# A change to a kernel

A Trainium2 kernel in Tile for eight cores. Each change is traced through the code before it is run; then its result is given, and at the end why.

## The inputs

From the reference program:

~~~python
D_MODEL = 1024
BATCH = 1
SEQ = 2048
DEPTH = 1
HEAD_DIM = 64
GLA_WIDTH = 3 * D_MODEL // 8
HGRN_WIDTH = 3 * D_MODEL // 8
MLSTM_WIDTH = D_MODEL - GLA_WIDTH - HGRN_WIDTH
GLA_HEADS = GLA_WIDTH // HEAD_DIM
GLA_DK = HEAD_DIM // 2
GLA_GATE_RANK = 16
GLA_GATE_TAU = 16.0
HGRN_HEADS = HGRN_WIDTH // HEAD_DIM
HGRN_DK = HEAD_DIM
MLSTM_HEADS = MLSTM_WIDTH // HEAD_DIM
MLSTM_CONV = 4
D_FF = 4 * D_MODEL
CHUNK = 64
EPS = 1e-6
IN_SPLITS = (GLA_HEADS * GLA_DK, GLA_HEADS * GLA_DK, GLA_WIDTH, GLA_GATE_RANK, GLA_WIDTH,
             HGRN_HEADS * HGRN_DK, HGRN_HEADS * HGRN_DK, HGRN_WIDTH, HGRN_WIDTH,
             2 * MLSTM_WIDTH, MLSTM_WIDTH, MLSTM_HEADS, MLSTM_HEADS, MLSTM_WIDTH)
D_IN = sum(IN_SPLITS)
IN_OFFSETS = tuple(int(o) for o in np.cumsum(IN_SPLITS)[:-1])
kernel_name = 'hybrid_gla_hgrn2_mlstm_adaln_trunk'
_first_inputs = setup_float32
_narrow_inputs = setup_float32
~~~

The reference program's inputs, by name, type and shape, before any split over the cores:

~~~text
x: bfloat16 [1, 2048, 1024]
c: bfloat16 [1, 1024]
w_ada: bfloat16 [1, 1024, 6144]
b_ada: bfloat16 [1, 6144]
norm_mix: bfloat16 [1, 1024]
norm_mlp: bfloat16 [1, 1024]
w_in: bfloat16 [1, 1024, 3736]
gla_w_gate: bfloat16 [1, 16, 192]
gla_b_gate: bfloat16 [1, 192]
gla_norm: bfloat16 [1, 64]
hgrn_lb_logits: bfloat16 [1, 384]
hgrn_norm: bfloat16 [1, 64]
mlstm_conv: bfloat16 [1, 4, 512]
mlstm_gate_b: bfloat16 [1, 8]
mlstm_norm: bfloat16 [1, 256]
w_out: bfloat16 [1, 1024, 1024]
w_ff1: bfloat16 [1, 1024, 4096]
w_ff2: bfloat16 [1, 4096, 1024]
final_norm: bfloat16 [1024]
~~~

## The kernel

This version passes the check below. Parts that the changes do not touch are left out, as marked.

~~~python
import ml_dtypes
import numpy as np
from concourse import bass, mybir
A = mybir.AluOpType
AF = mybir.ActivationFunctionType
AX = mybir.AxisListType
BF = mybir.dt.bfloat16
F32 = mybir.dt.float32
U16 = mybir.dt.uint16
NCORE = 8
T = 256
EPS = 1e-6
PAYW = 514
PIECES = ((0, 2), (64, 2), (128, 4), (160, 4), (192, 4), (224, 4))
BFN = ml_dtypes.bfloat16
def input_shard_spec():
    ax = ("core_a", "core_b", "hbm")
    return {"w_ada": (None, ax, None), "c": (None, ax)}
def _tables():
    p = np.arange(128)
    ident = np.eye(128, dtype=np.float32)
    ii = np.arange(32)[None, :]
    jj = (p % 32)[:, None]
    lv = [jj == ii]
    for l in range(5):
        B = 1 << l
# ... lines 27 to 50 left out
def kernel(tc, ins, outs):
    nc = tc.nc
    V, S, G, PE = nc.vector, nc.scalar, nc.gpsimd, nc.tensor
# ... lines 54 to 60 left out
    pairs_t = nc.inline_tensor(pairs_np)
    groups = [list(range(8))]
    def link(a, b, cls):
        tc.add_manual_dep(a.ins, b.ins.name, mybir.DependencyInfo(cls, mybir.DependencyReason.DATA), reason="order")
    def dep(a, b):
        link(a, b, mybir.DependencyClass.Sync)
    def order(a, b):
        link(a, b, mybir.DependencyClass.NoSync)
    phase = [None, []]
    def act(*a, **k):
        i = S.activation(*a, **k)
        if phase[0] is not None:
            order(i, phase[0])
        phase[1].append(i)
        return i
    def table(name):
        t = S.preload_act_table_set(name)
        for i in phase[1]:
            order(t, i)
        phase[0], phase[1] = t, []
    loads = []
    def wload(dst, src, after=None):
        i = nc.sync.dma_start(out=dst, in_=src)
        if len(loads) >= 3:
            dep(i, loads[-3])
        if after is not None:
            dep(i, after)
        loads.append(i)
        return i
    with tc.sbuf_pool(name="wts", bufs=10) as wp, tc.sbuf_pool(name="per", bufs=1) as per, \
            tc.psum_pool(name="psz", bufs=4) as pz, tc.psum_pool(name="pss", bufs=1) as pss:
        def zt(shape=(128, 512), dt=F32):
            return pz.tile(list(shape), dt, name="z", tag="z")
        def st(g, shape=(128, 2, 512), dt=F32):
            return pss.tile(list(shape), dt, name=f"sc{g}", tag=f"sc{g}")
        def wtile(cols):
            return wp.tile([128, 8, cols], BF, name="w", tag="w")
        cb = per.tile([128, 1], BF, name="cb")
        idb = per.tile([128, 128], BF, name="idb")
        R0 = per.tile([64, 128], BF, name="R0")
        R1 = per.tile([16, 128], BF, name="R1")
        big = per.tile([128, 324], BF, name="big")
        small = per.tile([4, 388], F32, name="small")
        negb = per.tile([68, 512], BF, name="negb")
        cm = per.tile([128, 24], F32, name="cm")
        wgp = per.tile([17, 6, 64], BF, name="wgp")
        gb0 = per.tile([4, 2], BF, name="gb0")
        wg = per.tile([128, 8, 96], BF, name="wg")
        xtm = per.tile([128, 2, 1024], BF, name="xtm")
        nc.sync.dma_start(out=cb[:], in_=ins["c"][0, :].rearrange("(p o) -> p o", o=1))
        S.dma_start(out=idb[:], in_=id_t[:, :])
        table("natural_log_exp_and_others")
        V.memset(wgp[:], 0.0)
        V.memset(wg[:], 0.0)
        ada1 = wtile(256)
        ada1f = ada1[:].rearrange("p k f -> p (k f)")
        nc.sync.dma_start(out=ada1f, in_=ins["w_ada"][0, :, 0:2048])
        pid = nc.sync.partition_id()
        early = tc.sbuf_pool(name="early", bufs=1)
        ep = early.__enter__()
        xh = ep.tile([3, 1024], BF, name="xh")
        xsrc = ins["x"][0, bass.ds(pid * T, T), :].rearrange("(a p) f -> p a f", p=128)
        nc.sync.dma_start(out=xtm[:, 0, :], in_=xsrc[:, 0, :])
        nc.sync.dma_start(out=xtm[:, 1, :], in_=xsrc[:, 1, :])
        prev = (pid + 7) % 8
        nc.sync.dma_start(out=xh[:], in_=ins["x"][0, :, :].rearrange("(c r) f -> c r f", r=T)[bass.ds(prev, 1), T - 3:T, :].rearrange("o r f -> (o r) f"))
        S.dma_start(out=R0[0:48, :], in_=ins["b_ada"][0, :].rearrange("(a f) -> a f", f=128))
        w_in = ins["w_in"][0, :, :].rearrange("(k p) f -> p k f", p=128)
        nc.sync.dma_start(out=R0[48:56, :], in_=ins["norm_mix"][0, :].rearrange("(a f) -> a f", f=128))
        nc.sync.dma_start(out=R0[56:64, :], in_=ins["norm_mlp"][0, :].rearrange("(a f) -> a f", f=128))
        onesb = per.tile([128, 128], BF, name="onesb")
        onesf = per.tile([128, 256], F32, name="onesf")
        epst = per.tile([128, 1], F32, name="epst")
        G.memset(onesb[:], 1.0)
        G.memset(onesf[:], 1.0)
        V.memset(epst[:], EPS)
        gl = per.tile([17, T], BF, name="gl")
        GT = per.tile([96, T], F32, name="GT")
        Lh = per.tile([68, T], BF, name="Lh")
        acc = [per.tile([128, 2, 6, 32], BF, name=f"acc{g}") for g in range(2)]
        V.memset(gl[:], 1.0)
        V.memset(GT[:], 0.0)
        V.memset(Lh[:], 0.0)
        for g in range(2):
            V.memset(acc[g][:], 0.0)
        ST = [per.tile([128, 2, 6, 128], BF, name=f"ST{g}") for g in range(2)]
        for g in range(2):
            G.memset(ST[g][:], 0.0)
        Q0 = per.tile([128, 3, T], BF, name="q0", tag="q0")
        K0 = per.tile([128, 3, T], BF, name="k0", tag="k0")
        sgc = per.tile([128, 1], F32, name="sgc")
        cond = per.tile([128, 1], BF, name="cond")
        V.tensor_scalar(sgc[:], cb[:], -80.0, None, A.max)
        sgc_i = act(sgc[:], sgc[:], AF.Exp, scale=-1.0)
        V.tensor_scalar(sgc[:], sgc[:], 1.0, None, A.add)
        V.reciprocal(sgc[:], sgc[:])
        cond_i = V.tensor_tensor(cond[:], cb[:], sgc[:], A.mult)
        for t in (Q0, K0):
            order(V.memset(t[:], 0.0), cond_i)
        def modpart(w, n, nm):
            p = zt()
            for u in range(n):
                mm_i = PE.matmul(p[:, u:u + 1], w[:, u * 128:(u + 1) * 128], cond[:], start=True, stop=True, skip_group_check=True)
            ml = per.tile([128, n], F32, name=nm + "l")
            mg = per.tile([128, 8, n], F32, name=nm + "g")
            fin = V.tensor_copy(ml[:], p[:, 0:n])
            with tc.collective(replica_groups=groups, shared_outs=[mg[:]], sems=1) as cc:
                (rs,) = cc.sems
                inc = cc.remote_dma_broadcast_einops(mg[:], ml[:], remote_sem=rs, repeat="R p f -> S p R f")
                cc.wait_inc(rs, inc, acquire=[mg[:]])
            return mg, fin, mm_i
        mg1, mod1, mod1m = modpart(ada1f, 16, "m1")
        def wcols(a, b, after=None):
            t = wtile(b - a)
            wload(t[:, 0:4, :], w_in[:, 0:4, a:b], after)
            wload(t[:, 4:8, :], w_in[:, 4:8, a:b], after)
            return t
        nc.sync.dma_start(out=R1[:], in_=ins["mlstm_conv"][0, :, :].rearrange("t (a f) -> (t a) f", f=128))
        w_gqk = wtile(384)
        wload(w_gqk[:, 0:4, :], w_in[:, 0:4, 0:384], mod1)
        nc.sync.dma_start(out=wg[:, :, 0:16], in_=w_in[:, :, 768:784])
        nc.sync.dma_start(out=wg[:, :, 32:36], in_=w_in[:, :, 3472:3476])
        nc.sync.dma_start(out=wg[:, :, 64:68], in_=w_in[:, :, 3476:3480])
        wload(w_gqk[:, 4:8, :], w_in[:, 4:8, 0:384])
        nc.sync.dma_start(out=wgp[0:16, :, 0:32], in_=ins["gla_w_gate"][0, :, :].rearrange("r (h f) -> r h f", f=32))
        nc.sync.dma_start(out=wgp[16:17, :, 0:32], in_=ins["gla_b_gate"][0:1, :].rearrange("o (h f) -> o h f", f=32))
        nc.sync.dma_start(out=gb0[:], in_=ins["mlstm_gate_b"][0, :].rearrange("(s h) -> h s", h=4))
        nc.sync.dma_start(out=big[:], in_=big_t[:, :])
        w_hf = wcols(1552, 1936)
        w_hq = wcols(1168, 1552)
        nc.sync.dma_start(out=small[:], in_=small_t[:, :])
        nc.sync.dma_start(out=negb[:], in_=neg_t[:, :])
        nc.sync.dma_start(out=cm[:], in_=core_t[bass.ds(pid, 1), :, :].rearrange("o p f -> (o p) f"))
        ada2 = wp.tile([128, 8, 512], BF, name="w", tag="w")
        ada2f = ada2[:].rearrange("p k f -> p (k f)")
        wload(ada2f[:, 0:2048], ins["w_ada"][0, :, 2048:4096])
        wload(ada2f[:, 2048:4096], ins["w_ada"][0, :, 4096:6144])
        w_mqk = wcols(2704, 3216)
        w_gv = wcols(384, 768)
        w_hi = wcols(1936, 2320)
        w_m = wcols(3216, 3736)
        w_gg = wcols(784, 1168)
        w_ho = wcols(2320, 2704)
        col0p = zt((128, 1024), BF)
        PE.transpose(col0p[:, 0:64], R0[:], idb[0:64, 0:64])
        col0 = per.tile([128, 64], F32, name="col0")
        V.tensor_copy(col0[:], col0p[:, 0:64])
        col1p = zt((128, 1024), BF)
        PE.transpose(col1p[:, 0:16], R1[:], idb[0:16, 0:16])
        col1 = per.tile([128, 16], F32, name="col1")
        col1_i = V.tensor_copy(col1[:], col1p[:, 0:16])
        c_conv = 0
        warm = st(1)
        for i in range(20):
            i = PE.matmul(warm[:, i % 2, 0:128], idb[:], idb[:], start=True, stop=True, skip_group_check=True)
            order(i, mod1m)
        W = 260
        hT = per.tile([128, 8, W], BF, name="hT", tag="hT")
        V.memset(hT[:, :, 0:1], 0.0)
        ssh = ep.tile([3, 1], F32, name="ssh")
        jk = ep.tile([128, 1024], BF, name="jk")
        jk2 = ep.tile([128, 1024], BF, name="jk2")
        jkh = ep.tile([3, 1024], BF, name="jkh")
        xs = ep.tile([128, 2, 1024], BF, name="xs")
        xhs = ep.tile([3, 1024], BF, name="xhs")
        xsum = [ep.tile([128, 2], F32, name=f"xsum{a}") for a in range(2)]
        for a in range(2):
            order(S.activation(jk[:, a * 512:a * 512 + 512], xtm[:, a, 0:512], AF.Square, accum_out=xsum[a][:, 0:1]), sgc_i)
            order(V.scalar_tensor_tensor(jk2[:, a * 512:a * 512 + 512], xtm[:, a, 512:1024], 1.0, xtm[:, a, 512:1024], A.mult, A.mult, accum_out=xsum[a][:, 1:2]), cond_i)
            V.tensor_tensor(xsum[a][:, 0:1], xsum[a][:, 0:1], xsum[a][:, 1:2], A.add)
        tpx = [zt((128, 4, 256), BF), st(0, (128, 4, 256), BF), zt((128, 4, 256), BF)]
        slot = [(0, 0), (0, 1), (0, 2), (0, 3), (1, 0), (2, 0), (2, 1), (2, 2)]
        for a in range(2):
            act(xsum[a][:, 0:1], xsum[a][:, 0:1], AF.Ln, scale=1.0 / 1024, bias=epst[:])
            xe_i = act(xsum[a][:, 0:1], xsum[a][:, 0:1], AF.Exp, scale=-0.5)
            V.tensor_scalar(xs[:, a, :], xtm[:, a, :], xsum[a][:, 0:1], None, A.mult)
            for k in range(8):
                PE.transpose(tpx[slot[k][0]][:, slot[k][1], a * 128:(a + 1) * 128], xs[:, a, k * 128:(k + 1) * 128], idb[:])
        mod1s = per.tile([128, 16], F32, name="mod1s")
        V.tensor_reduce(mod1s[:], mg1[:].rearrange("p r u -> p u r"), AX.X, A.add)
        V.tensor_tensor(mod1s[:], mod1s[:], col0[:, 0:16], A.add)
        sh1 = mod1s[:, 0:8]
        gs1 = per.tile([128, 8], F32, name="gs1")
        gs1_i = V.scalar_tensor_tensor(gs1[:], mod1s[:, 8:16], 1.0, col0[:, 48:56], A.add, A.mult)
        order(col1_i, gs1_i)
        for k in range(8):
            if k < 5:
                last_hT = V.tensor_scalar(hT[:, k, 4:260], tpx[slot[k][0]][:, slot[k][1], :], gs1[:, k:k + 1], sh1[:, k:k + 1], A.mult, A.add)
            else:
                S.activation(hT[:, k, 4:260], tpx[2][:, slot[k][1], :], AF.Identity, scale=gs1[:, k:k + 1], bias=sh1[:, k:k + 1])
        idf = per.tile([128, 128], F32, name="idf")
        V.tensor_copy(idf[:], idb[:])
        lvm = per.tile([128, 6, 32], U16, name="lvm")
        lv_i = V.tensor_copy(lvm[:], big[:, 0:192].rearrange("p (a b) -> p a b", b=32))
        caus = big[:, 192:320]
        oneh = per.tile([128, 4], F32, name="oneh")
        order(lv_i, last_hT)
        on_i = V.tensor_copy(oneh[:], big[:, 320:324])
        order(on_i, last_hT)
        order(S.activation(jkh[:], xh[:], AF.Square, accum_out=ssh[:]), xe_i)
        act(ssh[:], ssh[:], AF.Ln, scale=1.0 / 1024, bias=epst[0:3, :])
        act(ssh[:], ssh[:], AF.Exp, scale=-0.5)
# ... lines 263 to 266 left out
        hh0 = ep.tile([128, 8, 3], F32, name="hh0")
        V.tensor_tensor(hh0[:], tph[:, :, 0:3], gs1[:].unsqueeze(2).to_broadcast([128, 8, 3]), A.mult)
        V.tensor_tensor(hT[:, :, 1:4], hh0[:], sh1.unsqueeze(2).to_broadcast([128, 8, 3]), A.add)
        early.__exit__(None, None, None)
        mid = tc.sbuf_pool(name="mid", bufs=1, reuse_waits="tile")
        mp = mid.__enter__()
        Q = [Q0, mp.tile([128, 3, T], BF, name="q1", tag="q1")]
        K = [K0, mp.tile([128, 3, T], BF, name="k1", tag="k1")]
        F = [mp.tile([128, 3, T], F32, name=f"f{g}", tag=f"f{g}") for g in range(2)]
        Fb = [mp.tile([128, 3, T], BF, name=f"fb{g}", tag=f"fb{g}") for g in range(2)]
        S01 = [None, None]
        pay32 = mp.tile([128, PAYW // 2], F32, name="pay")
        scal = mp.tile([128, 16], F32, name="scal")
        gb = mp.tile([4, 2], F32, name="gb")
        V.tensor_copy(gb[:], gb0[:])
        V.memset(scal[:], 0.0)
        def perm(x):
            return x.rearrange("p (w c) -> p c w", c=8)
        def nat(x):
            return x.rearrange("p (c w) -> p c w", c=8)
        def zchan(ps, w, c0, m, n0=4, n=T, after=None):
            for k in range(8):
                i = PE.matmul(ps, w[:, k, c0:c0 + m], hT[:, k, n0:n0 + n], start=(k == 0), stop=(k == 7))
                if k == 0 and after is not None:
                    order(i, after)
            return i
        pg = zt()
        pg_i = zchan(pg[0:68, 0:T], wg, 0, 68)
        gl_i = S.activation(gl[0:16, :], pg[0:16, 0:T], AF.Copy)
        mi4 = mp.tile([4, T], F32, name="mi4", tag="mi4")
        mf4 = mp.tile([4, T], F32, name="mf4", tag="mf4")
        l4 = mp.tile([4, T], F32, name="l4", tag="l4")
        m4 = mp.tile([4, T], F32, name="m4", tag="m4")
        b4 = mp.tile([4, T], F32, name="b4", tag="b4")
        V.tensor_scalar(mf4[:], pg[64:68, 0:T], gb[:, 1:2], None, A.add)
        V.tensor_scalar(mi4[:], pg[32:36, 0:T], gb[:, 0:1], None, A.add)
        ga = mp.tile([128, 3, T], F32, name="ga", tag="ga")
        u = st(0)
        uf = u[:].rearrange("p b f -> p (b f)")
        for i in range(3):
            PE.matmul(uf[:, i * T:(i + 1) * T], wgp[:].rearrange("r h f -> r (h f)")[:, i * 128:(i + 1) * 128], gl[:], start=True, stop=True, skip_group_check=True)
        gaf = ga[:].rearrange("p t f -> p (t f)")
        def gqk(b, prev):
            p = zt()
            zchan(p[:, 0:T], w_gqk, b * 128, 128, after=pg_i)
            for j in range(4):
                c = b * 128 + j * 32
                h = c % 192 // 32
                src, r = p[j * 32:j * 32 + 32, 0:T], slice(h % 2 * 64, h % 2 * 64 + 32)
                dst = perm((Q if c < 192 else K)[0][r, h // 2, :])
                sc = 32.0 ** -0.5 if c < 192 else 1.0
                if b == 1:
                    i = S.activation(dst, nat(src), AF.Copy, scale=sc)
                else:
                    i = V.tensor_scalar(dst, nat(src), sc, None, A.mult)
                if prev is not None:
                    order(i, prev)
            return i
        gx = [S.activation(gaf, uf[:, 0:3 * T], AF.Abs)]
        q_i = gqk(0, None)
        gx.append(act(ga[:], ga[:], AF.Exp, scale=-1.0))
        gx.append(act(ga[:], ga[:], AF.Ln, bias=1.0))
        f_i = V.scalar_tensor_tensor(gaf, uf[:, 0:3 * T], 0.0, gaf, A.min, A.subtract)
        order(f_i, q_i)
        gx.append(gqk(1, gx[-1]))
        k_i = gqk(2, f_i)
        for x in (Fb, F):
            fexp = act(x[0][:].rearrange("p t (w c) -> p t c w", c=8), ga[:].rearrange("p t (c w) -> p t c w", c=8), AF.Exp, scale=1.0 / 16)
            order(fexp, gx[-1])
            gx.append(fexp)
        order(S.activation(l4[:], mf4[:], AF.Abs), fexp)
        act(l4[:], l4[:], AF.Exp, scale=-1.0)
        act(l4[:], l4[:], AF.Ln, bias=1.0)
        Tl, Tb, steps, tlast = {}, {}, {}, {}
        turn = [0]
        def st2():
            turn[0] ^= 1
            return st(turn[0])
        def blk(x, g, t, r, c):
            return perm(x[g][r, t, :])[:, c, :]
        def tchain(g):
            t32, tb = F[g], Fb[g]
            Tl[g], Tb[g] = [], []
            for l in range(8):
                Tl[g].append(t32)
                Tb[g].append(tb)
                n = 8 * (16 >> l) if l < 5 else T >> (l + 1)
                tn = mp.tile([128, 3, n], F32, name=f"T{g}{l}")
                if l < 5:
                    tv = t32[:].rearrange("p t (n s c) -> p (t n) s c", s=2, c=8)
                    tlast[g] = G.tensor_tensor(tn[:].rearrange("p t (n c) -> p (t n) c", c=8), tv[:, :, 0], tv[:, :, 1], A.mult)
                else:
                    tv = t32[:].rearrange("p t (n s) -> p (t n) s", s=2)
                    tlast[g] = G.tensor_tensor(tn[:].rearrange("p t n -> p (t n)"), tv[:, :, 0], tv[:, :, 1], A.mult)
                t32 = tn
                if l < 4:
                    tb = mp.tile([128, 3, n], BF, name=f"Tb{g}{l}")
                    S.activation(tb[:], tn[:], AF.Copy)
            Tl[g].append(t32)
        def unit32(g, lvl):
            u = st2()
            for t in range(3):
                for a in range(2):
                    for c in range(4):
                        for par in range(2):
                            r = slice(par * 64, par * 64 + 64)
                            x = (t * 2 + a) * 32
                            PE.matmul(u[c * 32:c * 32 + 32, par, x:x + 32], blk(K, g, t, r, a * 4 + c), blk(Q, g, t, r, a * 4 + c),
                                      start=True, stop=True, skip_group_check=True, tile_position=(par * 64, c * 32))
            return lambda: V.copy_predicated(acc[g][:], lvm[:, lvl:lvl + 1, :].unsqueeze(1).to_broadcast([128, 2, 6, 32]),
                                             u[:, :, 0:192].rearrange("p b (x i) -> p b x i", i=32))
        def advance(g, l):
            q, k, t32 = Q[g], K[g], Tl[g][l]
            B = 1 << l
            if l < 5:
                n = 16 // B
                v = lambda x: x[:].rearrange("p t (n s b c) -> p (t n) s b c", s=2, b=B, c=8)
                tb = Tb[g][l][:].rearrange("p t (n s c) -> p (t n) s c", s=2, c=8)
                sh = [128, 3 * n, B, 8]
                if l < 4:
                    V.tensor_tensor(v(q)[:, :, 1], v(q)[:, :, 1], tb[:, :, 0].unsqueeze(2).to_broadcast(sh), A.mult)
                    steps[g, l] = V.tensor_tensor(v(k)[:, :, 0], v(k)[:, :, 0], tb[:, :, 1].unsqueeze(2).to_broadcast(sh), A.mult)
                else:
                    qn = mp.tile([128, 3, T], BF, name=f"qn{g}")
                    kn = mp.tile([128, 3, T], BF, name=f"kn{g}")
                    w = lambda x: x[:].rearrange("p t (c s b) -> p t s b c", s=2, b=16)
                    V.tensor_tensor(w(qn)[:, :, 1], v(q)[:, :, 1], tb[:, :, 0].unsqueeze(2).to_broadcast(sh), A.mult)
                    steps[g, l] = V.tensor_tensor(w(kn)[:, :, 0], v(k)[:, :, 0], tb[:, :, 1].unsqueeze(2).to_broadcast(sh), A.mult)
                    S.activation(w(qn)[:, :, 0], v(q)[:, :, 0], AF.Copy)
                    S.activation(w(kn)[:, :, 1], v(k)[:, :, 1], AF.Copy)
                    Q[g], K[g] = qn, kn
            else:
                sh = [128, 3 * (T // (2 * B)), B]
                v = lambda x: x[:].rearrange("p t (n s b) -> p (t n) s b", s=2, b=B)
                tv = t32[:].rearrange("p t (n s) -> p (t n) s", s=2)
                V.tensor_tensor(v(q)[:, :, 1], v(q)[:, :, 1], tv[:, :, 0:1].to_broadcast(sh), A.mult)
                steps[g, l] = V.tensor_tensor(v(k)[:, :, 0], v(k)[:, :, 0], tv[:, :, 1:2].to_broadcast(sh), A.mult)
        def tree(g, room):
            fin = unit32(g, 0)
            fill(room)
            V.tensor_tensor(Q[g][:], Q[g][:], Fb[g][:], A.mult)
            fin()
            yield
            for l in range(8):
                if l < 5:
                    fin = unit32(g, l + 1)
                elif l == 5:
                    u = st2()
                    for t in range(3):
                        for a in range(2):
                            for c in range(2):
                                for par in range(2):
                                    r = slice(par * 64, par * 64 + 64)
                                    x = (t * 2 + a) * 32
                                    PE.matmul(u[c * 64:c * 64 + 32, par, x:x + 32], K[g][r, t, a * 128 + c * 64:a * 128 + c * 64 + 32], Q[g][r, t, a * 128 + c * 64 + 32:a * 128 + c * 64 + 64],
                                              start=True, stop=True, skip_group_check=True, tile_position=(par * 64, c * 64))
                    def fin(u=u):
                        for c in range(2):
                            S.activation(ST[g][c * 64:c * 64 + 32, :, :, c * 64 + 32:c * 64 + 64],
                                         u[c * 64:c * 64 + 32, :, 0:192].rearrange("p b (x i) -> p b x i", i=32), AF.Copy)
                        for c in range(4):
                            r = slice(c * 32, c * 32 + 32)
                            G.tensor_copy(ST[g][r, :, :, c * 32:c * 32 + 32], acc[g][r])
                elif l == 6:
                    u = st2()
                    for t in range(3):
                        for a in range(2):
                            for par in range(2):
                                r = slice(par * 64, par * 64 + 64)
                                x = (t * 2 + a) * 64
                                PE.matmul(u[0:64, par, x:x + 64], K[g][r, t, a * 128:a * 128 + 64], Q[g][r, t, a * 128 + 64:a * 128 + 128],
                                          start=True, stop=True, skip_group_check=True, tile_position=(par * 64, 0))
                    def fin(u=u):
                        S.activation(ST[g][0:64, :, :, 64:128], u[0:64, :, 0:384].rearrange("p b (x i) -> p b x i", i=64), AF.Copy)
                else:
# ... lines 442 to 447 left out
                    def fin(u=u):
                        S01[g] = mp.tile([128, 2, 3, 128], BF, name=f"S01{g}", tag=f"fb{g}")
                        S.activation(S01[g][:], u[:, :, 0:384].rearrange("p b (t i) -> p b t i", i=128), AF.Copy)
                if l < 7:
                    fill(room)
                advance(g, l)
                fin()
                yield
        tchain(0)
        hf = []
        for i in range(6):
            if i % 2 == 0:
                bank = zt()
            hf.append(bank[:, i % 2 * T:i % 2 * T + T])
            if i < 3:
                zchan(hf[i], w_hf, i * 128, 128)
        table("sigmoid_and_others")
        sg = mp.tile([128, 3, T], BF, name="sg", tag="sg")
        zq = mp.tile([128, 4, W], BF, name="zq", tag="zq")
        vt = mp.tile([128, 2, 768], BF, name="vt")
        vm = mp.tile([128, 2, 4, 65], BF, name="vm")
        gate = mp.tile([128, 2, 1024], BF, name="gate")
        V.memset(vm[:, :, :, 64:65], 1.0)
        qkm = mp.tile([128, 4, T], BF, name="qkm")
        sgm = mp.tile([128, 4, T], BF, name="sgm", tag="sgm")
        cdg = per.tile([128, 16, 128], BF, name="cdg", tag="cdg")
# ... lines 474 to 481 left out
        lend = mp.tile([128, 4], F32, name="lend")
        colT = mp.tile([128, 2, 96], F32, name="colT")
        wk = mp.tile([128, 2, 4], F32, name="wk")
        gsc = mp.tile([128, 8, 16], F32, name="gsc")
        mod2s = per.tile([128, 32], F32, name="mod2s")
        gs2 = per.tile([128, 8], F32, name="gs2")
        g1, sh2, sc2, g2 = [mod2s[:, i * 8:(i + 1) * 8] for i in range(4)]
        box = {}
        def zchang(ps, w, c0, m, n0=4, n=T):
            for k in range(8):
                PE.matmul(ps, w[:, k, c0:c0 + m], hT[:, k, n0:n0 + n], start=(k == 0), stop=(k == 7))
                yield 1
        def ztokg(us, a, parts):
            for k in range(8):
                for u, (w, c0, n) in zip(us, parts):
                    PE.matmul(u[:, 0:n], hT[:, k, 4 + a * 128:132 + a * 128], w[:, k, c0:c0 + n], start=(k == 0), stop=(k == 7))
                    yield n / 256
        def ztok(a, parts):
            us = [zt() for _ in parts]
            for _ in ztokg(us, a, parts):
                pass
            return us
        def kt_t(g):
            kt = (mp if g else per).tile([128, 2, 384], BF, name=f"kt{g}", tag=f"q{g}")
            tp = zt((128, 1024), BF)
            for a in range(2):
                for t in range(3):
                    PE.transpose(tp[:, (a * 3 + t) * 128:(a * 3 + t + 1) * 128], K[g][:, t, a * 128:(a + 1) * 128], idb[:])
            S.activation(kt[:].rearrange("p a f -> p (a f)"), tp[:, 0:768], AF.Copy)
            return kt
        def endstate(g, kt):
            up = zt()
            for t in range(3):
                for a in range(2):
                    PE.matmul(up[:, t * 128:t * 128 + 128], kt[:, a, t * 128:(t + 1) * 128],
                              vt[:, a, g * 384 + t * 128:g * 384 + (t + 1) * 128], start=(a == 0), stop=(a == 1), skip_group_check=True)
            for par in range(2):
                r = slice(par * 64, par * 64 + 64)
                V.tensor_copy(payu[r, g], up[r, 0:384].rearrange("p (t v) -> p t v", v=128)[:, :, par * 64:par * 64 + 64])
        def mlstm_scan():
            order(V.tensor_tensor_scan(b4[:], onesf[0:4, :], m4[:], 0.0, A.mult, A.add), list(steps.values())[-1])
            g4 = GT[0:4, :]
            G.tensor_tensor(g4, mi4[:], b4[:], A.subtract)
            G.tensor_copy(GT[64:68, :], b4[:])
        def mlstm_max():
            L4 = mp.tile([4, T], F32, name="L4", tag="mf4")
            order(V.tensor_tensor_scan(L4[:], onesf[0:4, :], GT[0:4, :], -1e30, A.mult, A.max), list(steps.values())[-1])
            G.tensor_copy(GT[32:36, :], L4[:])
            last = mp.tile([4, 2], F32, name="last")
            V.tensor_copy(last[:, 0:1], L4[:, 255:256])
            V.tensor_copy(last[:, 1:2], b4[:, 255:256])
            ldg = mp.tile([4, 4], F32, name="ldg")
            V.tensor_scalar(ldg[:], id4, last[:, 0:1], None, A.mult)
            box["last"], box["ldg"], box["L4"] = last, ldg, L4
        def mlstm_cols():
            last, ldg, L4 = box["last"], box["ldg"], box["L4"]
            p = zt()
            for i in range(2):
                PE.matmul(p[:, 2 * i:2 * i + 2], sel[:, i, :], last[:], start=True, stop=True, skip_group_check=True)
            PE.matmul(p[:, 4:8], one4, ldg[:], start=True, stop=True, skip_group_check=True)
            for a in range(2):
                PE.transpose(p[:, 16 + a * 96:16 + (a + 1) * 96], GT[:, a * 128:(a + 1) * 128], idf[0:96, 0:96])
            V.tensor_copy(scal[:, 6:10], p[:, 0:4])
            V.tensor_copy(lend[:], p[:, 4:8])
            V.tensor_copy(colT[:].rearrange("p a f -> p (a f)"), p[:, 16:208])
            V.tensor_tensor(wk[:], colT[:, :, 0:4], lend[:].unsqueeze(1).to_broadcast([128, 2, 4]), A.subtract)
            for g in range(2):
                G.tensor_copy(scal[:, g * 3:g * 3 + 3], Tl[g][8][:, :, 0])
            with tc.collective(replica_groups=groups, shared_outs=[gsc[:]], sems=1) as cc:
                (rs,) = cc.sems
                inc = cc.remote_dma_broadcast_einops(gsc[:], scal[:], remote_sem=rs, repeat="R p f -> S p R f")
                cc.wait_inc(rs, inc, acquire=[gsc[:]])
            r1 = mp.tile([4, T], F32, name="r1", tag="l4")
            h1 = mp.tile([4, T], BF, name="h1")
            G.tensor_copy(Lh[0:4, :], L4[:])
            G.tensor_tensor(r1[:], L4[:], Lh[0:4, :], A.subtract)
            G.tensor_copy(h1[:], r1[:])
            G.tensor_copy(Lh[32:36, :], h1[:])
            G.tensor_tensor(r1[:], r1[:], h1[:], A.subtract)
            G.tensor_copy(Lh[64:68, :], r1[:])
        def mod2():
            V.tensor_reduce(mod2s[:], box["mg2"][:].rearrange("p r u -> p u r"), AX.X, A.add)
            V.tensor_tensor(mod2s[:], mod2s[:], col0[:, 16:48], A.add)
            V.scalar_tensor_tensor(gs2[:], sc2, 1.0, col0[:, 56:64], A.add, A.mult)
        def between():
            yield from zchang(hf[3], w_hq, 0, 128)
            for i in range(3):
                act(perm(F[1][:, i, :]), nat(hf[i]), AF.Sigmoid)
                act(perm(K[1][:, i, :]), nat(hf[i]), AF.Sigmoid, scale=-1.0)
            order(G.tensor_scalar(m4[:], mf4[:], 0.0, None, A.min), tlast[0])
            G.tensor_tensor(m4[:], m4[:], l4[:], A.subtract)
            act(sg[:, 0, :], hf[3], AF.Sigmoid)
            for i in range(1, 3):
                yield from zchang(hf[3 + i], w_hq, i * 128, 128)
            for i in range(1, 3):
                act(sg[:, i, :], hf[3 + i], AF.Sigmoid)
            for i in range(3):
                V.tensor_tensor(perm(Q[1][:, i, :]), nat(hf[3 + i]), nat(sg[:, i, :]), A.mult)
            tchain(1)
            G.tensor_copy(Fb[1][:], F[1][:])
            box["mg2"] = modpart(ada2f, 32, "m2")[0]
            yield 4
            for i in range(4):
                p = zt()
                yield from zchang(p[:, 0:W], w_mqk, i * 128, 128, 0, W)
                S.activation(zq[:, i, :], p[:, 0:W], AF.Copy)
            V.tensor_scalar(zq[:, :, 0:4], zq[:, :, 0:4], cm[:, 0:1], None, A.mult)
            mlstm_scan()
            mlstm_max()
            for a in range(2):
                us = [zt(), zt()]
                yield from ztokg(us, a, [(w_gv, 0, 384), (w_hi, 0, 384)])
                for b in range(2):
                    S.activation(vt[:, a, b * 384:b * 384 + 384], us[b][:, 0:384], AF.Copy)
                if a == 0:
                    yield 0
                    mlstm_cols()
            mod2()
            for i in range(4):
                p = zt()
                for tap in range(4):
                    PE.matmul(p[:, 0:T], cdg[:, tap * 4 + i, :], zq[:, i, 1 + tap:1 + tap + T], start=(tap == 0), stop=(tap == 3))
                    yield 1
                act(sgm[:, i, :], p[:, 0:T], AF.Sigmoid)
                if i < 2:
                    V.tensor_tensor(qkm[:, i, :], p[:, 0:T], sgm[:, i, :], A.mult)
                else:
                    V.scalar_tensor_tensor(qkm[:, i, :], p[:, 0:T], 0.125, sgm[:, i, :], A.mult, A.mult)
            kt0 = kt_t(0)
            yield 3
            table("natural_log_exp_and_others")
            act(wk[:], wk[:], AF.Exp)
            us = [zt()]
            yield from ztokg(us, 0, [(w_m, 0, 256)])
            S.activation(vm[:, 0, :, 0:64], us[0][:, 0:256].rearrange("p (h f) -> p h f", f=64), AF.Copy)
            endstate(0, kt0)
            yield 4
            us = [zt()]
            yield from ztokg(us, 1, [(w_m, 0, 256)])
            S.activation(vm[:, 1, :, 0:64], us[0][:, 0:256].rearrange("p (h f) -> p h f", f=64), AF.Copy)
            tp = zt((128, 1024), BF)
            for a in range(2):
                for i in range(2):
                    PE.transpose(tp[:, a * 256 + i * 128:a * 256 + i * 128 + 128], qkm[:, 2 + i, a * 128:(a + 1) * 128], idb[:])
            ktm = mp.tile([128, 2, 256], BF, name="ktm")
            V.tensor_tensor(ktm[:].rearrange("p a (h f) -> p (a h) f", f=64), tp[:, 0:512].rearrange("p (x f) -> p x f", f=64),
                            wk[:].rearrange("p a h -> p (a h)").unsqueeze(2).to_broadcast([128, 8, 64]), A.mult)
            yield 6
            p = zt()
            for i in range(2):
                for a in range(2):
                    PE.matmul(p[:, i * 130:(i + 1) * 130], ktm[:, a, i * 128:(i + 1) * 128],
                              vm[:, a, 2 * i:2 * i + 2, :].rearrange("p h f -> p (h f)"), start=(a == 0), stop=(a == 1), skip_group_check=True)
            for par in range(2):
                r = slice(par * 64, par * 64 + 64)
                S.activation(paym[r], p[r, 0:260].rearrange("p (i f) -> p i f", f=130)[:, :, par * 65:par * 65 + 65], AF.Copy)
        filler = between()
        def fill(room):
            while room > 0:
                c = next(filler, None)
                if c is None:
                    return
                room -= c
        t0, t1 = tree(0, 6), tree(1, 8)
        for _ in range(6):
            next(t0)
        for _ in range(3):
            next(t1)
            next(t0)
        for _ in t1:
            pass
        fill(1e9)
        endstate(1, kt_t(1))
        def rowbc(vec, dst, gd, after=None):
            gd_i = G.tensor_tensor(gd[:], idb[:].unsqueeze(1).to_broadcast([128, 8, 128]), vec.unsqueeze(2).to_broadcast([128, 8, 128]), A.mult)
            if after is not None:
                order(gd_i, after)
            for h in range(2):
                u = st(0)[:, 0, :]
                for k in range(4):
                    PE.matmul(u[:, k * 128:k * 128 + 128], onesb[:], gd[:, h * 4 + k, :], start=True, stop=True, skip_group_check=True)
                S.activation(dst[:, h * 512:(h + 1) * 512], u, AF.Copy)
        g1b = per.tile([128, 1024], BF, name="g1b", tag="g1b")
        g2b = per.tile([128, 1024], BF, name="g2b")
        gath32 = mp.tile([128, 8, PAYW // 2], F32, name="gath")
# ... lines 667 to 671 left out
        rowbc(g1, g1b, mp.tile([128, 8, 128], BF, name="gd", tag="mixT"), tlast[1])
# ... lines 673 to 685 left out
        Ac = mp.tile([128, 3, 12, 6], F32, name="Ac")
        bt = mp.tile([128, 3, 12, 2], F32, name="bt")
# ... lines 688 to 690 left out
        first = V.tensor_tensor(Ac[:, 0, 0:8], gf[:, :, 0:6], mm.to_broadcast([128, 8, 6]), A.mult)
        order(first, steps[1, 7])
        second = V.tensor_tensor(bt[:, 0, 0:8], gl2[:, :, :, 1], mm.to_broadcast([128, 8, 2]), A.mult)
        order(second, first)
        V.tensor_tensor(Ac[:, 0, 0:8], Ac[:, 0, 0:8], mi_.to_broadcast([128, 8, 6]), A.add)
        for s in range(2):
# ... lines 697 to 699 left out
        er = mp.tile([128, 8, 2], F32, name="er")
        tot = mp.tile([128, 2], F32, name="tot")
        Min = mp.tile([128, 2], F32, name="Min")
        V.tensor_tensor(er[:], bt[:, 2, 0:8], bt[:, 2, 4:12], A.add)
        Wb = mp.tile([128, 7, 6], BF, name="Wb")
        suf = mp.tile([128, 7, 6], F32, name="suf")
# ... lines 706 to 715 left out
        r4 = mp.tile([128, 2, 2], F32, name="r4")
# ... lines 717 to 719 left out
        Mr = mp.tile([128, 4], F32, name="Mr")
        V.tensor_copy(Mr[:], p[:, 0:4])
        Mb = Mr[:].unsqueeze(1).to_broadcast([128, 2, 4])
        Gt = mp.tile([128, 2, 4], F32, name="Gt")
        s12 = mp.tile([128, 3, 2, 4], F32, name="s12")
# ... lines 725 to 730 left out
        Wm = mp.tile([128, 4, 384], BF, name="Wm")
# ... lines 732 to 741 left out
        Pm = mp.tile([128, 4, 384], BF, name="Pm", tag="ga")
# ... lines 743 to 749 left out
        gain = mp.tile([128, 1024], BF, name="gain", tag="sgm")
# ... lines 751 to 754 left out
        def gates_z(a):
            sge[a] = per.tile([128, 1024], F32, name="sge", tag="cdg")
            u = ztok(a, [(w_gg, 0, 384), (w_ho, 0, 384)])
            guz[a] = u[0]
            u += ztok(a, [(w_m, 264, 256)])
            return [act(sge[a][:, i * 384:i * 384 + n], u[i][:, 0:n], AF.Exp, scale=-1.0) for i, n in ((0, 384), (1, 384), (2, 256))]
        def gates_f(a, eng):
            e = sge[a]
            eng.tensor_scalar(e[:], e[:], 1e18, None, A.min)
            l = act(e[:], e[:], AF.Ln, bias=1.0)
            s = act(gate[:, a, :], e[:], AF.Exp, scale=-1.0)
            m = V.tensor_tensor(gate[:, a, 0:384], guz[a][:, 0:384], gate[:, a, 0:384], A.mult)
            return [l, s], [m, eng.tensor_tensor(gate[:, a, :], gate[:, a, :], gain[:], A.mult)]
# ... lines 768 to 778 left out
        for c in range(8):
            t = wp.tile([128, 4, 1024], BF, name="w", tag="w")
# ... lines 781 to 801 left out
        SB = mp.tile([128, 6, 128], BF, name="SB", tag="sg")
        CB = mp.tile([128, 2, 130], BF, name="CB")
        G.memset(SB[:], 0.0)
        G.memset(CB[:], 0.0)
        tU = mp.tile([128, 7, 64, 6], BF, name="tU")
# ... lines 807 to 809 left out
        tM = mp.tile([128, 7, 2, 65], BF, name="tM")
# ... lines 811 to 822 left out
        mixT = mp.tile([128, 8, T], BF, name="mixT", tag="mixT")
        x2p = [per.tile([128, 1024 // ng], BF, name=f"x2p{n}") for n, (t0, ng) in enumerate(PIECES)]
        x2n = per.tile([128, 2, 1024], BF, name="x2n", tag="cdg")
# ... lines 826 to 834 left out
        for i in g0m:
            order(i, tU_i)
        line, aline = [tU_i], []
        def dve(i):
            order(i, line[-1])
            line.append(i)
        def sc(i):
            if aline:
                order(i, aline[-1])
            aline.append(i)
        for a in range(2):
            y[a] = mp.tile([128, 1024], BF, name="y", tag=f"f{a}")
            sqo[a] = (mp if a else per).tile([128, 2, 384], BF, name="sqo", tag=f"k{a}")
            rr[a] = mp.tile([128, 16], F32, name=f"rr{a}")
            hm[a] = mp.tile([128, 4, 65], F32, name="hm", tag=("mi4", "m4")[a])
            hi_[a] = mp.tile([128, 4, 65], F32, name="hi", tag=("b4", "l4")[a])
            dn[a] = mp.tile([128, 4], F32, name=f"dn{a}")
            mu[a] = mp.tile([128, 4], F32, name=f"mu{a}")
            hc[a] = mp.tile([128, 4, 64], F32, name=f"hc{a}")
            sqm[a] = mp.tile([128, 4, 64], BF, name=f"sqm{a}")
            sc(act(sqo[a][:], os_[a][:, :, 0:384], AF.Square))
            dve(V.tensor_tensor(hm[a][:], om0s[a][:, 0:260].rearrange("p (h f) -> p h f", f=65), s12[:, 0, a, :].unsqueeze(2).to_broadcast([128, 4, 65]), A.mult))
        def inter(a):
            dve(V.tensor_tensor(hi_[a][:], om1s[a][:, 0:260].rearrange("p (h f) -> p h f", f=65), s12[:, 1, a, :].unsqueeze(2).to_broadcast([128, 4, 65]), A.mult))
            G.tensor_tensor(hm[a][:], hm[a][:], hi_[a][:], A.add)
        def sums(a):
            dve(V.tensor_reduce(rr[a][:, 0:12], sqo[a][:].rearrange("p g (h f) -> p (g h) f", f=64), AX.X, A.add))
            sc(act(rr[a][:, 0:12], rr[a][:, 0:12], AF.Ln, scale=1.0 / 64, bias=epst[:]))
            sc(act(rr[a][:, 0:12], rr[a][:, 0:12], AF.Exp, scale=-0.5))
        def means(a):
            dve(V.tensor_reduce(mu[a][:], hm[a][:, :, 0:64], AX.X, A.add))
            G.tensor_scalar(mu[a][:], mu[a][:], 1.0 / 64, None, A.mult)
            G.tensor_tensor(hc[a][:], hm[a][:, :, 0:64], mu[a][:].unsqueeze(2).to_broadcast([128, 4, 64]), A.subtract)
            sc(act(sqm[a][:], hc[a][:], AF.Square))
        def tmix(a, h):
            tp = st(a, (128, 4, 128), BF)
            for k in range(4):
                PE.transpose(tp[:, k, :], y[a][:, (h * 4 + k) * 128:(h * 4 + k + 1) * 128], idb[:])
            sc(S.activation(mixT[:, h * 4:h * 4 + 4, a * 128:(a + 1) * 128], tp[:], AF.Copy))
        def scaled(a):
            dve(V.tensor_tensor(y[a][:, 0:768].rearrange("p (g h f) -> p g h f", g=2, f=64), os_[a][:, :, 0:384].rearrange("p g (h f) -> p g h f", f=64),
                                rr[a][:, 0:12].rearrange("p (g h) -> p g h", g=2).unsqueeze(3).to_broadcast([128, 2, 6, 64]), A.mult))
            dve(V.tensor_tensor(y[a][:, 0:768], y[a][:, 0:768], gate[:, a, 0:768], A.mult))
            tmix(a, 0)
        def denom(a):
            dve(V.scalar_tensor_tensor(dn[a][:], hm[a][:, :, 64], -1.0, hm[a][:, :, 64], A.mult, A.max))
            dve(V.tensor_tensor(dn[a][:], dn[a][:], s12[:, 2, a, :], A.max))
            dve(V.reciprocal(dn[a][:], dn[a][:]))
        def var(a):
            rm = rr[a][:, 12:16]
            dve(V.tensor_reduce(rm, sqm[a][:], AX.X, A.add))
            dve(V.tensor_tensor(rm, rm, dn[a][:], A.mult))
            dve(V.tensor_tensor(rm, rm, dn[a][:], A.mult))
            sc(act(rm, rm, AF.Ln, scale=1.0 / 64, bias=epst[:]))
            sc(act(rm, rm, AF.Exp, scale=-0.5))
        def lnorm(a):
            rm = rr[a][:, 12:16]
            dve(V.tensor_tensor(rm, rm, dn[a][:], A.mult))
            dve(V.tensor_tensor(y[a][:, 768:1024].rearrange("p (h f) -> p h f", f=64), hc[a][:], rm.unsqueeze(2).to_broadcast([128, 4, 64]), A.mult))
            dve(V.tensor_tensor(y[a][:, 768:1024], y[a][:, 768:1024], gate[:, a, 768:1024], A.mult))
            tmix(a, 1)
        us = [None, None]
        hT2 = per.tile([128, 8, T], BF, name="hT2", tag="hT")
        def project(a, ks):
            if us[a] is None:
                us[a] = [zt(), zt()]
                for hf in range(2):
                    PE.matmul(us[a][hf][:], idb[:], xtm[:, a, hf * 512:(hf + 1) * 512], start=True, stop=False)
            for hf in range(2):
                for k in ks:
                    PE.matmul(us[a][hf][:], mixT[:, k, a * 128:(a + 1) * 128], wo[hf][:, k, :], start=False, stop=(k == 7))
        def norm2(a):
            u = us[a]
            ss2 = per.tile([128, 2], F32, name=f"ss2{a}")
            jk3 = per.tile([128, 2, 512], BF, name="jk3", tag="g1b")
# ... lines 910 to 918 left out
        def modulate(a):
            c = slice(a * 128, (a + 1) * 128)
            for k in range(4):
                dve(V.tensor_scalar(hT2[:, k, c], tp2[0][:, k, c], gs2[:, k:k + 1], sh2[:, k:k + 1], A.mult, A.add))
                last = act(hT2[:, k + 4, c], tp2[1][:, k, c], AF.Identity, scale=gs2[:, k + 4:k + 5], bias=sh2[:, k + 4:k + 5])
            return last
        def keep(a, after):
            for n, (t0, ng) in enumerate(PIECES):
                if t0 // 128 == a:
                    nt, w = 128 // ng, 1024 // ng
                    for q in range(ng):
                        hf, c0 = q * w // 512, q * w % 512
                        src, dst = us[a][hf][t0 % 128:t0 % 128 + nt, c0:c0 + w], x2p[n][q * nt:(q + 1) * nt, :]
                        if hf == 0:
                            dve(V.tensor_copy(dst, src))
                        else:
                            order(act(dst, src, AF.Copy), after)
        inter(0)
        inter(1)
# ... lines 938 to 965 left out
        aT = lp.tile([128, 32, T], BF, name="aT")
        def ff1(m0, nb, c0, c1):
            u = zt()
            n = c1 - c0
            for s in range(nb):
                m = m0 + s
                for k in range(8):
                    PE.matmul(u[:, s * n:(s + 1) * n], f1[m // 4][:, k, (m % 4) * 128:(m % 4) * 128 + 128], hT2[:, k, c0:c1], start=(k == 0), stop=(k == 7), skip_group_check=True)
            fv = lp.tile([128, 512], BF, name="fv", bufs=3)
            S.activation(fv[:], u[:], AF.Relu)
            fvv = fv[:].rearrange("p (a t) -> p a t", t=n)
            V.tensor_tensor(aT[:, m0:m0 + nb, c0:c1], fvv, fvv, A.mult)
        NH = 2
# ... lines 979 to 987 left out
        for m in range(NH * 4, 32, 2):
            ff1(m, 2, 0, T)
            if m == 16:
                rowbc(g2, g2b, lp.tile([128, 8, 128], BF, name="gd2"))
        pair = {}
        for ng in sorted({ng for _, ng in PIECES}):
            nt, w = 128 // ng, 1024 // ng
            fnp = lp.tile([128, w], BF, name=f"fnp{ng}")
            g2p = lp.tile([128, w], BF, name=f"g2p{ng}")
# ... lines 997 to 1000 left out
            pr = lp.tile([128, 128], F32, name=f"pair{ng}")
            nc.sync.dma_start(out=pr[:], in_=pairs_t[ng // 2 - 1, :, :])
            pair[ng] = (fnp, g2p, pr)
        def send(dst, src):
            with tc.collective(replica_groups=groups, shared_outs=[dst], sems=1) as cc:
                (rs,) = cc.sems
                inc = cc.remote_dma_broadcast_einops(dst, src, remote_sem=rs, repeat="R p f -> S p R f")
                cc.wait_inc(rs, inc, acquire=[dst])
        orows = out[0, :, :].rearrange("(r q) f -> q r f", q=T)
        def finish_piece(n, x3p, sp):
# ... lines 1011 to 1015 left out
            rp = lp.tile([128, 1], F32, name="rp", bufs=2)
            act(rp[:], pp[:, 0, 0:1], AF.Ln, scale=1.0 / 1024, bias=epst[:])
            act(rp[:], rp[:], AF.Exp, scale=-0.5)
            yp = lp.tile([128, w], BF, name=f"yp{ng}", bufs=2)
            V.scalar_tensor_tensor(yp[:], x3p[:], rp[:], fnp[:], A.mult, A.mult)
            gp = lp.tile([128, 8, w], BF, name=f"gp{n}")
# ... lines 1022 to 1025 left out
        for n, (t0, ng) in enumerate(PIECES):
# ... lines 1027 to 1035 left out
            x3p = lp.tile([128, w], F32, name=f"x3p{ng}", bufs=2)
            jkp = lp.tile([128, w], BF, name=f"jkp{ng}", bufs=2)
            sp = lp.tile([128, 1], F32, name="sp", bufs=2)
# ... lines 1039 to 1045 left out
~~~

## The check

Each version is built for the chip and then run in the instruction-level simulator with its race detector on. The run must end, and the outputs must be finite and agree with the reference within bounds. A version can fail by a data race, a semaphore race, a deadlock, NaN or inf, wrong values, a read of memory that it has not written, or a refusal by the build. The simulator fills memory that was never written with NaN and refuses most reads of bytes that still belong to an earlier tile. Tile gives a tile its slot at its first write; tiles of one tag take their slots in the order in which the code first writes them, while other ready work may be reordered; a deadlock over slots is found when the kernel is built. The race detector takes semaphore waits and drains, with what follows from them, as order. Queue order serves between TensorE's matmuls and transposes, except in the row-tile case below; on another engine it does not order a compute instruction's write after an earlier compute instruction's read, whatever the distance. It also counts as data races, when nothing orders them, two engines on one PSUM bank and 32-partition quadrant, reads included; two matmuls from different row tiles of one tiling mode into one bank and quadrant; and two Pool instructions in which different Q7 cores both read or both write the same 16 partitions, the cores being counted from each operand's start partition. A wait on an engine's compute instruction covers its earlier compute instructions. Most reads of SBUF or PSUM bytes last written under another tensor's name are refused, padding included.

## Change 1, to the kernel above

~~~diff
--- before.py
+++ after.py
@@ -157,6 +157,7 @@
         cond_i = V.tensor_tensor(cond[:], cb[:], sgc[:], A.mult)
         for t in (Q0, K0):
             order(V.memset(t[:], 0.0), cond_i)
+        steps = {}
         def modpart(w, n, nm):
             p = zt()
             for u in range(n):
@@ -164,6 +165,8 @@
             ml = per.tile([128, n], F32, name=nm + "l")
             mg = per.tile([128, 8, n], F32, name=nm + "g")
             fin = V.tensor_copy(ml[:], p[:, 0:n])
+            if steps:
+                order(fin, list(steps.values())[-1])
             with tc.collective(replica_groups=groups, shared_outs=[mg[:]], sems=1) as cc:
                 (rs,) = cc.sems
                 inc = cc.remote_dma_broadcast_einops(mg[:], ml[:], remote_sem=rs, repeat="R p f -> S p R f")
@@ -337,7 +340,7 @@
         order(S.activation(l4[:], mf4[:], AF.Abs), fexp)
         act(l4[:], l4[:], AF.Exp, scale=-1.0)
         act(l4[:], l4[:], AF.Ln, bias=1.0)
-        Tl, Tb, steps, tlast = {}, {}, {}, {}
+        Tl, Tb, tlast = {}, {}, {}
         turn = [0]
         def st2():
             turn[0] ^= 1
@@ -575,8 +578,6 @@
                 yield from zchang(hf[3 + i], w_hq, i * 128, 128)
             for i in range(1, 3):
                 act(sg[:, i, :], hf[3 + i], AF.Sigmoid)
-            for i in range(3):
-                V.tensor_tensor(perm(Q[1][:, i, :]), nat(hf[3 + i]), nat(sg[:, i, :]), A.mult)
             tchain(1)
             G.tensor_copy(Fb[1][:], F[1][:])
             box["mg2"] = modpart(ada2f, 32, "m2")[0]
@@ -585,6 +586,8 @@
                 p = zt()
                 yield from zchang(p[:, 0:W], w_mqk, i * 128, 128, 0, W)
                 S.activation(zq[:, i, :], p[:, 0:W], AF.Copy)
+                for x in ((0,), (1, 2), (), ())[i]:
+                    order(V.tensor_tensor(perm(Q[1][:, x, :]), nat(hf[3 + x]), nat(sg[:, x, :]), A.mult), list(steps.values())[-1])
             V.tensor_scalar(zq[:, :, 0:4], zq[:, :, 0:4], cm[:, 0:1], None, A.mult)
             mlstm_scan()
             mlstm_max()
~~~

### Trace

1. The diff, hunk by hunk.
- Hunk 1 creates `steps = {}` before `modpart`.
- Hunk 2 adds a NoSync edge from `fin` (a VectorE copy, PSUM tag "z" to `ml`) to the latest entry of `steps`, if one exists.
- Hunk 3 drops `steps` from the later dict line, so the early dict stays in use.
- Hunk 4 removes the three products that write `Q[1]` from `hf[3..5]` and `sg`, ahead of `tchain(1)`.
- Hunk 5 puts them inside the zq loop: x=0 after the `zq[:, 0]` copy, x=1 and 2 after the `zq[:, 1]` copy, each ordered after the last `steps` entry.

2. Does one dict serve all users? `modpart`, `advance` and `between` are closures over the same `steps`, and no printed line rebinds it. The first `modpart` call (m1) comes before any `advance`, so `if steps:` skips the edge. That closes hunks 1 to 3 on naming.

3. Could `list(steps.values())[-1]` meet an empty dict? The generator has to be counted. `fill(6)` runs once in `tree(0, 6)` before any level, then once per level before `advance`. The filler yields 8 ones for `hf[3]`, then 8 and 8 for `hf[4]` and `hf[5]`: 24 in all.
- Fill 1 (unit 0): yields 1-6.
- Fill 2 (l=0): 7-12, then `advance(0,0)`.
- Fill 3 (l=1): 13-18, then `advance(0,1)`.
- Fill 4 (l=2): 19-24, then `advance(0,2)`.
- Fill 5 (l=3): resumes after `hf[5]`, traces the sigmoids, `tchain(1)` and `modpart`, takes `yield 4`, and has room 2 left: zq i=0, k=0 and 1.
- Fill 6 (l=4): k=2 to 7 of zq i=0, room 0.

At fill 5 `steps` holds (0,0), (0,1), (0,2), so the index is legal and the m2 edge points back to `steps[0,2]`. Nothing fails there.

4. Do the PSUM slots of tag "z" still turn over, now that `hf[3..5]` live longer? The three hf banks hold (hf0, hf1), (hf2, hf3), (hf4, hf5), and m2's `p` takes the fourth slot. The zq i=0 tile can take the first bank, whose readers are the earlier sigmoids. The product x=0 releases the second bank, and x=1, 2 the third; both are traced before zq i=2 asks for its tile. The zq i=1 tile can use the second bank or m2's. No cycle over slots follows from these lines.

5. Are the moved operands legal? `Q[1][:, x, :]` is BF in SBUF, `hf` is the single PSUM input and `sg` is SBUF, all on VectorE, as in the removed line. The Trainium skill's PSUM page allows VectorE at most one tensor input from PSUM, and that holds here.

6. Who reads `Q[1]`, and is it written by then? `for _ in range(6): next(t0)` covers fills 1 to 6, ending with l=4. Next, `next(t1)` starts `tree(1, 8)`, whose first line is `fin = unit32(g, 0)`, followed by `fill(room)`. At that moment the filler is suspended at the eighth yield of zq i=0; the `zq[:, 0]` copy and the x=0 product have not been traced.

7. `unit32(1, 0)` issues matmuls with `blk(Q, g, t, r, a * 4 + c)` for t = 0, 1, 2, so it reads all of `Q[1]`. That tile is `mp.tile([128, 3, T], BF, name="q1", tag="q1")`, in a pool opened after `early` closed. The memset loop covers only `(Q0, K0)`. `gqk` writes only `[0]`. The removed lines were the only earlier writer of `Q[1]`, and they ran in fill 5. `K[1]` is still written there by the sigmoids.

8. Might the count be off by one yield? Even with x=0 resumed earlier, x=1 and x=2 come only after eight further zq i=1 yields, while `unit32(1, 0)` reads t=1 and t=2. The finding does not hang on the boundary.

9. What follows in t1? `fill(8)` traces the x=0 product and zq i=1's eight matmuls, then stops. `V.tensor_tensor(Q[g][:], Q[g][:], Fb[g][:], A.mult)` then reads t=1, 2 still unwritten. The later fill writes x=1, 2 without the `Fb` factor, so those values would be wrong too.

10. Weighing: the edges and PSUM slots show no fault. The read of `Q[1]` by `unit32(1, 0)` precedes every write in traced order, and dependencies are drawn from that order, so no schedule mends it. How the builder treats a read of a tile with no slot yet is not shown; the direct description is a read of never-written memory. The forecast is failure by such a read, with wrong values behind it.

Verdict before the run: it reads memory that it has not written, or goes out of bounds (chance of passing: 3 in 100).

### Result

The version read memory that it had not written, or went out of bounds.

~~~text
concourse.bass_interp.WorkerFailure: Worker process crashed during simulation: 1 (exit code 1), 2 (exit code 1), 3 (exit code 1), 4 (exit code 1), 5 (exit code 1), 6 (exit code 1), 7 (exit code 1), 8 (exit code 1)
Worker 1 raised RuntimeError: Attempt to read data for sbuf tensor q1_349 (id: 63) accessed memory that's potentially conflicting with
- xh_136 (line 121, id: 19)
(The other workers' errors are in this exception's `raised`, and on stderr.)
~~~

## Trying a fix

Steps 6 to 8 hold. `q1_349` (id 63) is `Q[1]`, read by `unit32(1, 0)` before hunk 5's products are traced; `xh_136` (line 121, id 19) is the `early` tile whose bytes it still meets. The products must precede the sixth fill's end; directly after `modpart` suffices.

~~~diff
--- before.py
+++ after.py
@@ -582,4 +582,6 @@
             G.tensor_copy(Fb[1][:], F[1][:])
             box["mg2"] = modpart(ada2f, 32, "m2")[0]
+            for x in range(3):
+                order(V.tensor_tensor(perm(Q[1][:, x, :]), nat(hf[3 + x]), nat(sg[:, x, :]), A.mult), list(steps.values())[-1])
             yield 4
             for i in range(4):
@@ -587,6 +589,4 @@
                 yield from zchang(p[:, 0:W], w_mqk, i * 128, 128, 0, W)
                 S.activation(zq[:, i, :], p[:, 0:W], AF.Copy)
-                for x in ((0,), (1, 2), (), ())[i]:
-                    order(V.tensor_tensor(perm(Q[1][:, x, :]), nat(hf[3 + x]), nat(sg[:, x, :]), A.mult), list(steps.values())[-1])
             V.tensor_scalar(zq[:, :, 0:4], zq[:, :, 0:4], cm[:, 0:1], None, A.mult)
             mlstm_scan()
~~~

All three products are now traced in fill 5, one fill before `unit32(1, 0)`, and still come after the m2 copy with edges to `steps[0, 2]`. The edges point backwards. The three hf banks leave m2's `p` the fourth slot, and the first zq tile needs only a bank that the sigmoids or the m2 copy release. No tile is added. The remaining risk is a timing-dependent race in left-out lines, which seems small. Chance of passing: 90 in 100.

The patched version passed the check.

The run confirms that tracing the products before `unit32(1, 0)` cures the fault; it says nothing of a chip, on which the patched version was not run. The delay past `modpart` and the `steps` edges stay. The split placement after the zq copies is given up. "Steps 6 to 8 hold" is too wide: step 7's "`K[1]` is still written there" is false, as those sigmoids are traced in fill 2.

## Why change 1 failed

The deciding rule is the check's: most reads of bytes that still belong to an earlier tile are refused, and this matmul read of `Q[1]` was. Before the change, the three products traced ahead of `tchain(1)` were the writer that protected the reads of `Q[1]`; `memset` covers only `Q0` and `K0`. A chip would be harmed too (not run): by the code the matmuls use leftover bytes as queries.

The trace in hindsight. The forecast was right. Step 6 decided it, by finding the filler suspended at the eighth yield of zq i=0 when `unit32(1, 0)` is traced; step 7 supplied the missing writer. Two details are false, and the verdict turns on neither. Step 7 puts the writes of `K[1]` in fill 5, but the sigmoids that write `K[1]` are traced in fill 2, right after the eighth yield. Step 3 says that a fill runs once per level, but l = 7 has none (`if l < 7`). Step 10 left open how the builder treats such a read: the build let it through and the simulator refused it. Step 9's second fault, x=1 and 2 written after the `Fb` product, is real on the printed lines but was not reached; the patched version does not have it, since all three products are traced in fill 5.

To carry over. When a write is moved to a later point of a generator that is drained by a yield budget, count the yields up to the first reader's trace point. Count explicit yields such as `yield 4` too, since they spend budget without tracing work.
